# A change to a kernel

A Trainium2 kernel in raw Bass. Each change is traced through the code before it is run; then its result is given, and at the end why.

## The inputs

From the reference program:

~~~python
D_MODEL = 1024
BATCH = 1
SEQ = 256
DEPTH = 2
F32 = jnp.float32
DN_ALPHA = (2.0 * DEPTH) ** 0.25
DN_BETA = (8.0 * DEPTH) ** -0.25
LN_EPS = 1e-5
A_WIDTH = D_MODEL // 2
A_HEADS = 4
A_VDIM = A_WIDTH // A_HEADS
A_QKDIM = A_VDIM // 2
A_COLS = 3 * A_WIDTH
A_QBLOCK = 128
A_NORM_EPS = 1e-5
B_WIDTH = D_MODEL // 2
B_HEAD = 64
B_HEADS = B_WIDTH // B_HEAD
B_LORA_W = 64
B_LORA_A = 64
B_LORA_G = 128
B_COLS = 3 * B_WIDTH + B_LORA_W + B_LORA_A + B_LORA_G
B_SPLITS = (B_WIDTH, 2 * B_WIDTH, 3 * B_WIDTH, 3 * B_WIDTH + B_LORA_W, 3 * B_WIDTH + B_LORA_W + B_LORA_A)
B_LNX_EPS = 64e-5
C_DK = 128
C_DV = 128
C_KHEADS = D_MODEL // 128
C_VHEADS = 2 * C_KHEADS
C_QK_W = C_KHEADS * C_DK
C_V_W = C_VHEADS * C_DV
C_QKV_W = 2 * C_QK_W + C_V_W
C_COLS = C_QKV_W + C_V_W + 2 * C_VHEADS
C_SPLITS = (C_QKV_W, C_QKV_W + C_V_W, C_QKV_W + C_V_W + C_VHEADS)
C_CONV = 4
C_CHUNK = 64
C_NORM_EPS = 1e-6
N_EXPERTS = 64
TOP_K = 8
N_GROUPS = 8
TOPK_GROUPS = 4
ROUTE_SCALE = 2.5
~~~

## The kernel

This version passes the check below. Parts that the changes do not touch are left out, as marked.

~~~python
# ... lines 1 to 5 stand in the diff
F32 = mybir.dt.float32
F32R = mybir.dt.float32r
I32 = mybir.dt.int32
ALU = mybir.AluOpType
ACT = mybir.ActivationFunctionType
AX = mybir.AxisListType.X
P = 128
SEQ, D = 256, 1024
TT = SEQ // P
KT = D // P
# ... lines 16 to 27 left out
RING = 4
WIDE = 4096
NARROW = 2048
CH = WIDE // KT
C_ID, C_STRICT, C_INCL, C_ONES, C_TRIU = 0, 128, 256, 384, 512
# ... lines 33 to 35 left out
C_SEG = C_HALF + P
C_LOW = C_SEG + P
C_IOTA = C_LOW + P
C_G8 = C_IOTA + SLOTS
# ... lines 40 to 46 stand in the diff
    f = np.arange(P)[None, :]
    same = (p // 64) == (f // 64)
    c = np.zeros((P, C_END), np.float32)
    c[:, C_ID:C_ID + P] = p == f
    c[:, C_STRICT:C_STRICT + P] = same & (p < f)
    c[:, C_INCL:C_INCL + P] = same & (p <= f)
    c[:, C_ONES:C_ONES + P] = 1.0
# ... lines 54 to 71 left out
class Sems(dict):
# ... lines 73 to 75 left out
    def __missing__(self, name):
        self[name] = self.ctx.enter_context(self.nc.semaphore(name))
        return self[name]
def spread(ap, axis, shape):
    return ap.unsqueeze(axis).broadcast_to(shape)
def build_program(nc, a, out, stages=("M0", "E0", "M1", "E1")):
    with ExitStack() as ctx:
# ... lines 83 to 91 stand in the diff
        lnb = sb("ln_bias", [P, D])
# ... lines 93 to 105 stand in the diff
        def cm(col, n=P):
            return cst[:, col:col + n]
        def area(at, *dims, base=arena):
            n = int(np.prod(dims))
            v = base[:, at:at + n]
            names = "abcd"[:len(dims)]
            if len(dims) == 1:
                return v
            return v.rearrange(f"p ({' '.join(names)}) -> p {' '.join(names)}", **dict(zip(names, dims)))
# ... lines 115 to 150 left out
        wide_at, narrow_at = {}, {}
        nw = nn = 0
        for st in stages:
# ... lines 154 to 162 left out
        ROOT = {name: n + 1 for n, name in enumerate(x for st in stages for x in roots.get(st, []) + ["ln_" + st])}
        def inv_root(act, t, name):
            act.wait_ge(S["square_ready"], ROOT[name])
            nc.scalar.activation(t, t, ACT.Ln).then_inc(S["root_ready"], 1)
            act.wait_ge(S["root_ready"], 2 * ROOT[name] - 1)
            nc.scalar.activation(t, t, ACT.Exp, scale=-0.5).then_inc(S["root_ready"], 1)
        def w_load(n):
# ... lines 170 to 175 stand in the diff
        raw = area(0, 14, SEQ + 1)
# ... lines 177 to 196 stand in the diff
        ncols = area(small + 418, 8)
        lam2 = area(small + 426, 2)
        lam = area(small + 428, 1)
        smax = area(small + 429, 2, 4)
        ssum = area(small + 437, 2, 4)
        arms = area(small + 445, 4)
        bonus = area(small + 449, TT, 8)
# ... lines 204 to 211 left out
        N = [area(1024 * i, 4, SEQ, base=nflat) for i in range(8)]
# ... lines 213 to 226 left out
        def wv(n, w):
            return wide[:, n % RING, 0:KT * w].rearrange("p (k c) -> p k c", k=KT)
        def unit0(h):
            return (h % 2) * 4 + h // 2
        def m0_loads(sp, wide_chunk):
            w_in = a["l0_w_in"].rearrange("(p k) c -> p k c", k=KT)
            n = wide_at["M0"]
            for c in range(7):
                wide_chunk(n + c, w_in[:, :, c * CH:min((c + 1) * CH, 3328)])
            w_out = a["l0_w_out"].rearrange("(p k) c -> p k c", k=KT)
            for c in range(2):
# ... lines 238 to 243 stand in the diff
                           ).then_inc(S["mixer_in"], 16)
            pool.dma_start(ang, a["l0_a_norm_g"].partition_broadcast(P)).then_inc(S["mixer_in"], 16)
            pool.dma_start(lora[0:64, :], a["l0_b_w2"]).then_inc(S["mixer_in"], 16)
            pool.dma_start(lora[64:128, :], a["l0_b_a2"]).then_inc(S["mixer_in"], 16)
# ... lines 248 to 253 stand in the diff
        def solve_pool(pool, s, AT):
            pool.wait_ge(S["AT_ready"], s + 1)
            for lv in range(LEVELS):
                for b in range(4):
# ... lines 258 to 261 left out
                    nc.gpsimd.tensor_tensor(QT_of(s)[:, 4 * b:4 * b + 4, :], AT[:, 4 * b:4 * b + 4, 0:P],
                                            spread(cm(C_LVL + lv * P), 1, [P, 4, P]), ALU.mult).then_inc(S["QT_ready"], 1)
# ... lines 264 to 303 left out
        def solve_dve(dve, v, s):
# ... lines 305 to 313 left out
            for lv in range(1, LEVELS):
                for b in range(4):
                    blk = slice(4 * b, 4 * b + 4)
                    if lv < LEVELS - 1:
                        dve.wait_ge(S["XQX_done"], 16 * s + 4 * (lv - 1) + b + 1)
                        dve.wait_ge(S["X_ready"], 20 * s + 4 * (lv - 1) + b + 1)
                        v.tensor_tensor(X[:, blk, :], X[:, blk, :], ps[:, 4 + 2 * (b % 2), :].rearrange("p (u c) -> p u c", u=4),
                                        ALU.subtract).then_inc(S["X_ready"], 1)
                    dve.wait_ge(S["XQXT_done"], 20 * s + 4 * (lv - 1) + b + 1)
                    dve.wait_ge(S["XT_ready"], 24 * s + 4 * (lv - 1) + b + 1)
                    v.tensor_tensor(XT[:, blk, :], XT[:, blk, :], ps[:, 5 + 2 * (b % 2), :].rearrange("p (u c) -> p u c", u=4),
                                    ALU.subtract).then_inc(S["XT_ready"], 1)
        def m0_pe(pe):
# ... lines 327 to 349 stand in the diff
                    for c in range(2):
                        r = slice(64 * c, 64 * c + 64)
                        bank, col = (4 + 2 * c + h // 2, (h % 2) * kw) if qb else (4 + c, h * kw)
                        last = mm(ps[:, bank, col:col + kw], qkT[r, h, qb * P:(qb + 1) * P], qkT[r, 4 + h, 0:kw],
# ... lines 354 to 374 left out
            pe.wait_ge(S["unit_out"], 6)
# ... lines 376 to 389 left out
            pe.wait_ge(S["mixer_in"], M0_IN)
# ... lines 391 to 487 left out
            for b in range(4):
                tt, half = divmod(b, 2)
# ... lines 490 to 493 left out
            for h in range(2):
                n = base + 7 + h
                pe.wait_ge(*w_load(n))
                for tt in range(TT):
                    for kt in range(KT):
                        last = mm(ps[:, 2 * tt + h, :], xT[:, kt, tt * P:(tt + 1) * P], wv(n, CH)[:, kt, :],
                                  start=(kt == 0), stop=(kt == KT - 1))
                last.then_inc(S["wide_used"], 1)
                if h == 0:
                    continue
        def m0_act(act):
# ... lines 505 to 512 stand in the diff
                elif u < 6:
                    nc.scalar.copy(vA[:, :, (u - 4) * 256:(u - 3) * 256], src).then_inc(S["unit_out"], 1)
                else:
                    nc.scalar.copy(raw[:, 2 * (u - 6):2 * (u - 6) + 2, 1:SEQ + 1], src).then_inc(S["unit_out"], 1)
            def softmax_exp(qb):
                act.wait_ge(S["shifted"], 2 - qb)
                kw = (qb + 1) * P
                A_(sc[:, :, :, 0:kw], sc[:, :, :, 0:kw], ACT.Exp).then_inc(S["probs_ready"], 1)
# ... lines 521 to 523 left out
            A_(lam2, lam2, ACT.Exp).then_inc(S["scalar_step"], 1)
# ... lines 525 to 535 left out
            A_(mixT[0:64, 12, :], mixT[0:64, 12, :], ACT.Tanh).then_inc(S["scalar_step"], 1)
            A_(mixT[:, 13, :], mixT[:, 13, :], ACT.Exp, scale=-1.0).then_inc(S["scalar_step"], 1)
            act.wait_ge(S["vector_step"], STEP["ncols_ready"])
            for r in range(2):
                act.wait_ge(S["lora_done"], r + 1)
                for t in range(4):
                    A_(N[2 * r][:, t, :], ps[:, 4 + 2 * r + t // 2, (t % 2) * SEQ:(t % 2 + 1) * SEQ], ACT.Exp,
                       bias=ncols[:, 4 * r + t:4 * r + t + 1], scale=-1.0).then_inc(S["decay_exp"], 1)
            act.wait_ge(S["tensor_step"], STEP["g_done"])
            nc.scalar.copy(g_tm, ps[:, 0:2, :]).then_inc(S["scalar_step"], 1)
            inv_root(act, N[7], "kk")
            act.wait_ge(S["vector_step"], STEP["cum_ready"])
            A_(N[0], N[0], ACT.Exp, scale=-EM).then_inc(S["decays"], 1)
            A_(N[5], N[1], ACT.Exp, scale=-EM).then_inc(S["decays"], 1)
            act.wait_ge(S["decays"], 2)
            A_(N[1], N[1], ACT.Exp, scale=EM).then_inc(S["decays"], 1)
            act.wait_ge(S["tensor_step"], STEP["bonus_done"])
            nc.scalar.copy(bonus, ps[:, 4, 0:16].rearrange("p (t h) -> p t h", t=TT)).then_inc(S["scalar_step"], 1)
            for q in range(4):
                act.wait_ge(S["factors_turned"], 2 * q + 1)
                nc.scalar.copy(tm4[:, q, 0, :], ps[:, 2 * q, :]).then_inc(S["tm_a"], 1)
            act.wait_ge(S["tensor_step"], STEP["bv_done"])
            nc.scalar.copy(BV, ps[:, 0:2, :]).then_inc(S["scalar_step"], 1)
            solve_act(act, 0)
            act.wait_ge(S["tensor_step"], STEP["xk_done"])
            nc.scalar.copy(XKT, ps[:, 2:4, :].rearrange("p a (t c) -> p a t c", t=4)).then_inc(S["scalar_step"], 1)
# ... lines 562 to 566 left out
        def m0_dve(dve, v, link):
            ts_, tt_, stt = v.tensor_scalar, v.tensor_tensor, v.scalar_tensor_tensor
            def bc(c0, n=4):
                return spread(cols[:, c0:c0 + n], 2, [P, n, SEQ])
            def mix_unit(u):
                i = 2 * (u - 6)
                dve.wait_ge(S["unit_out"], u + 1)
# ... lines 574 to 602 left out
            def softmax_b(qb):
# ... lines 604 to 612 left out
                tt_(attn[:, :, 0:kw], sc[:, 0, :, 0:kw], sc[:, 1, :, 0:kw], ALU.subtract).then_inc(S["attn_ready"], 1)
            def attnT_out(qb):
                dve.wait_ge(S["attn_turned"], 2 - qb)
                if qb:
                    v.tensor_copy(attnT, ps[:, 6:8, :].rearrange("p b (h k c) -> p (b h) k c", h=2, k=2)).then_inc(S["attnT_ready"], 1)
# ... lines 618 to 681 left out
            tt_(N[6], N[6], bc(30), ALU.mult).then_inc(S["vector_step"], 1)
# ... lines 683 to 690 left out
            tt_(gammaT, N[4], N[1], ALU.mult).then_inc(S["vector_step"], 1)
            for q in range(4):
                dve.wait_ge(S["factors_turned"], 2 * q + 2)
                dve.wait_ge(S["tm_a"], q + 1)
                v.tensor_copy(tm4[:, q, 1, :], ps[:, 2 * q + 1, :]).then_inc(S["tm_ready"], 2)
# ... lines 696 to 739 left out
            ts_(gvar, gvar, 1.0 / 64, 64e-5, ALU.mult, ALU.add).then_inc(S["square_ready"], 1)
# ... lines 741 to 749 left out
            tt_(y_tok[:, :, 512:1024], Y2, g_tm, ALU.mult).then_inc(S["rwkv_out"], 1)
# ... lines 751 to 754 left out
            dve.wait_ge(S["wide_used"], RING + wide_at["M0"] + 9)
        M1_UNITS, VH, KH = 24, 16, 8
        qkF = area(0, 16, SEQ)
        yT16 = area(0, 16, SEQ)
        k_tm = area(4096, TT, KH, P)
# ... lines 760 to 763 left out
        craw = area(16384, 2, 2, SEQ + 4)
# ... lines 765 to 768 left out
        w_ba = area(0, KT, 32, base=lngf)
        ong = area(256, P, base=lngf)
        alog = area(384, VH, base=lngf)
        dtb = area(400, VH, base=lngf)
        beta = area(416, TT, VH, base=lngf)
        xa = area(448, TT, VH, base=lngf)
        ab = area(480, TT, VH, base=lngf)
        gg = area(512, TT, VH, base=lngf)
        gcs = area(544, TT, VH, base=lngf)
        eg = area(576, TT, VH, base=lngf)
        kd = area(608, TT, VH, base=lngf)
        bg = area(640, TT, VH, base=lngf)
        glb = area(672, 4, VH, base=lngf)
        wflat = wide[:, :, :].rearrange("p a b -> p (a b)")
        X1, XT1, T11, QT1, AT1, vb, kbg, Ed = (area(2048 * i, VH, P, base=wflat) for i in range(8))
# ... lines 784 to 789 stand in the diff
            w_in = a["l1_w_in"].rearrange("(p k) c -> p k c", k=KT)
            n = wide_at["M1"]
            for c in range(12):
                wide_chunk(n + c, w_in[:, :, c * CH:(c + 1) * CH])
            w_out = a["l1_w_out"].rearrange("(p k) c -> p k c", k=16)
            sp.wait_ge(S["uw_out"], 4)
            for c in range(4):
# ... lines 797 to 802 stand in the diff
            pool.dma_start(ccols, a["l1_conv_cols"].rearrange("p (t j) -> p t j", j=4)).then_inc(S["mixer_in"], 16)
            pool.dma_start(ong, a["l1_norm_g"].partition_broadcast(P)).then_inc(S["mixer_in"], 16)
# ... lines 805 to 812 stand in the diff
                for b in range(4):
                    TTg(Dr[:, 4 * b:4 * b + 4, :], spread(cm(C_SEG), 1, [P, 4, P]),
                        spread(gg[:, r, 4 * b:4 * b + 4], 2, [P, 4, P]), ALU.mult).then_inc(S["seg_ready"], 1)
                kk = spread(k_tm[:, r], 2, [P, KH, 2, P])
                pool.wait_ge(S["k_tm_ready"], 4)
                TTg(kbg.rearrange("p (h r) c -> p h r c", r=2), kk,
# ... lines 819 to 821 left out
                TTg(kdec.rearrange("p (h r) c -> p h r c", r=2), kk,
                    spread(kd[:, r, :].rearrange("p (h r) -> p h r", r=2), 3, [P, KH, 2, P]), ALU.mult).then_inc(S["kdec_ready"], 1)
                solve_pool(pool, SOLVE1 + r, AT1)
            pool.wait_ge(S["gdn_out"], 2)
        def m1_pe(pe):
# ... lines 827 to 859 stand in the diff
                        for hf in range(2):
                            for o in range(2):
                                c = 2 * tt + hf
                                last = mm(ps[64 * o:64 * o + 64, 7, (4 + c) * VH:(5 + c) * VH],
                                          cst[:, C_HALF + 64 * hf:C_HALF + 64 * hf + 64], gg[:, tt, :], start=True, stop=True)
# ... lines 865 to 874 left out
                if 10 <= u < 14:
                    b = u - 10
                    pe.wait_ge(S["sq_ready"], b + 1)
                    if b:
                        pe.wait_ge(S["square_ready"], ROOT[f"qk{b - 1}"])
# ... lines 880 to 886 stand in the diff
                    pe.wait_ge(S["qk_normed"], 3 + b)
                    if b:
                        pe.wait_ge(S["k_tm_ready"], 2)
                    for tt in range(TT):
                        for t in range(4):
                            last = tr(ps[:, 6 + tt, t * P:(t + 1) * P], qkF[:, 8 + 4 * b + t, tt * P:(tt + 1) * P], ident)
                        last.then_inc(S["k_turned"], 1)
            for r in range(2):
                tok = slice(r * P, (r + 1) * P)
                for b in range(4):
                    pe.wait_ge(S["seg_ready"], 4 * r + b + 1)
                    if r == 0:
                        pe.wait_ge(S["unit_out"], U0 + M1_UNITS)
# ... lines 900 to 903 left out
                if r == 0:
                    pe.wait_ge(S["k_tm_ready"], 4)
# ... lines 906 to 973 left out
            for j in range(4):
                n = base + 12 + j
                pe.wait_ge(*w_load(n))
                w4 = wide[:, n % RING, :].rearrange("p (k c) -> p k c", k=4)
                for tt in range(TT):
                    for h in range(2):
                        for k in range(4):
                            last = mm(ps[:, 2 * tt + h, :], yT16[:, 4 * j + k, tt * P:(tt + 1) * P], w4[:, k, h * 512:(h + 1) * 512],
                                      start=(j == 0 and k == 0), stop=(j == 3 and k == 3))
# ... lines 983 to 996 stand in the diff
                A_(dst, cacc[:, u % 2], ACT.Silu).then_inc(S["conv_act"], 1)
            def v_unit(u):
                act.wait_ge(S["v_turned"], u - 7)
# ... lines 1000 to 1013 stand in the diff
                    A_(z_tm[:, :, 2 * (u - 16):2 * (u - 16) + 2, :], ps[:, u % 4, :].rearrange("p (a b c) -> p a b c", a=TT, b=2),
                       ACT.Silu).then_inc(S["unit_out"], 1)
                if 1 <= u <= 16:
# ... lines 1017 to 1031 stand in the diff
                    A_(Ed[:, 4 * b:4 * b + 4, :], ps[:, b, :].rearrange("p (u c) -> p u c", u=4), ACT.Exp).then_inc(S["seg_exp"], 1)
                for b in range(4):
                    act.wait_ge(S["at_turned"], 4 * r + b + 1)
                    if r:
                        act.wait_ge(S["av_done"], 8)
                    nc.scalar.copy(aT_[:, 4 * b:4 * b + 4, :], ps[:, 4 + b, :].rearrange("p (u c) -> p u c", u=4)).then_inc(S["aT_out"], 1)
                solve_act(act, SOLVE1 + r)
                act.wait_ge(S["w1_done"], 4 * r + 4)
                nc.scalar.copy(wT, ps[:, 4:8, :].rearrange("p b (u c) -> p (b u) c", u=4)).then_inc(S["uw_out"], 1)
                inv_root(act, o_ms[:, r, :], f"gdn{r}")
            for i in (0, 2, 4, 6):
                tt, q = divmod(i, 4)
                act.wait_ge(S["outs_turned"], B4 + i + 1)
                nc.scalar.copy(yT16[:, 4 * q:4 * q + 4, tt * P:(tt + 1) * P], ps[:, i, :].rearrange("p (k t) -> p k t", k=4)
# ... lines 1046 to 1065 stand in the diff
                    dve.wait_ge(S["conv_act"], u - 1)
                elif u >= 10:
                    dve.wait_ge(S["v_turned"], u - 9)
                for j in range(4):
                    for t in range(2):
                        w = ccols[:, 2 * u + t, j:j + 1]
                        src = craw[:, u % 2, t, j:j + SEQ]
                        dst = cacc[:, u % 2, t, :]
                        if j == 0:
                            last = ts_(dst, src, w, None, ALU.mult)
                        else:
                            last = stt(out=dst, in0=src, scalar=w, in1=dst, op0=ALU.mult, op1=ALU.add)
# ... lines 1078 to 1109 stand in the diff
                    v.tensor_copy(k_tm[:, tt, 4 * b:4 * b + 4, :], ps[:, 6 + tt, :].rearrange("p (t c) -> p t c", t=4)
                                  ).then_inc(S["k_tm_ready"], 1)
            dve.wait_ge(S["qk_normed"], 4)
            dve.wait_ge(S["v_turned"], 8)
            dve.wait_ge(S["unit_out"], U0 + M1_UNITS)
            v.memset(St, 0.0).then_inc(S["state_ready"], 1)
# ... lines 1116 to 1123 stand in the diff
                    dve.wait_ge(S["seg_exp"], 4 * r + b + 1)
                    link(tt_(Ed[:, blk, :], Ed[:, blk, :], spread(cm(C_LOW), 1, [P, 4, P]), ALU.mult))
                dve.wait_ge(S["kkqk_done"], 2 * r + 2)
                for b in range(4):
                    blk = slice(4 * b, 4 * b + 4)
# ... lines 1129 to 1132 left out
                    tt_(A1[:, blk, :], A1[:, blk, :], spread(beta[:, r, blk], 2, [P, 4, P]), ALU.mult).then_inc(S["A_ready"], 1)
# ... lines 1134 to 1140 left out
                tt_(vb, v_tm[:, r], spread(beta[:, r, :], 2, [P, VH, P]), ALU.mult).then_inc(S["vb_ready"], 1)
# ... lines 1142 to 1147 left out
                for hf in range(2):
# ... lines 1149 to 1152 left out
                    for b in range(4):
                        blk = slice(4 * b, 4 * b + 4)
                        dve.wait_ge(S["wS_done"], 4 * c + b + 1)
                        tt_(vnew[rows, blk, :], u_[rows, blk, :], bank(b), ALU.subtract).then_inc(S["vnew_ready"], 1)
# ... lines 1157 to 1174 left out
                ts_(o_ms[:, r, :], o_ms[:, r, :], 1.0 / P, 1e-6, ALU.mult, ALU.add).then_inc(S["square_ready"], 1)
# ... lines 1176 to 1178 left out
                tt_(o, o, spread(o_ms[:, r, :], 2, [P, VH, P]), ALU.mult).then_inc(S["gdn_out"], 1)
# ... lines 1180 to 1184 left out
            dve.wait_ge(S["wide_used"], RING + wide_at["M1"] + 16)
# ... lines 1186 to 1192 left out
        def _(sp):
            sp.dma_start(x_tok[:, :, :], a["x"][0].rearrange("(t p) d -> p t d", p=P)).then_inc(S["x_in"], 16)
            sp.dma_start(cst[:, :], a["constants"]).then_inc(S["const_in"], 16)
            def wide_chunk(n, src):
                sp.wait_ge(S["wide_used"], n + 1)
                nk, w = src.shape[1:]
                dst = wide[:, n % RING, 0:nk * w].rearrange("p (k c) -> p k c", k=nk)
                for k0, k1 in ((0, nk // 4), (nk // 4, nk // 2), (nk // 2, nk)):
                    sp.dma_start(dst[:, k0:k1, :], src[:, k0:k1, :]).then_inc(w_load(n)[0], 16)
# ... lines 1202 to 1275 left out
        def _(pe):
            mm = nc.tensor.matmul
            def turn_x(i):
# ... lines 1279 to 1283 left out
                for b in range(4):
                    tt, half = divmod(b, 2)
                    for k in range(4):
                        kt = 4 * half + k
# ... lines 1288 to 1299 left out
            def expert_loop(o, iters, base, wide0, narrow0, k):
                q = S
                with pe.Fori(0, iters) as it:
                    pe.wait_ge(q[o + "onehot_ready"], it + (base + k + 1))
                    gather(o)
                    for p in range(2):
                        for e in range(2):
                            n = wide0 + 2 * p + e
                            pe.wait_ge(q[f"{o}wide_loaded{n % RING}"], it * 48 + 48 * (n // RING + 1))
                        for kt in range(KT):
                            if p == 0 and kt % 2 == 0:
                                pe.wait_ge(q[o + ("gathered_lo" if kt < 4 else "gathered_hi")], it * 2 + (2 * base + kt % 4 // 2 + 1))
                            for e in range(2):
                                last = mm(ps[64 * e:64 * e + 64, 4 + p, :], hTe[:, p, kt, 64 * e:64 * e + 64],
                                          gu_view((wide0 + 2 * p + e) % RING, kt), start=(kt == 0), stop=(kt == KT - 1))
                                if kt == KT - 1:
                                    last.then_inc(q[o + ("wide_used" if e == 0 else "gate_up_done")], 1)
                                if (p, kt, e) == (1, 0, 0):
                                    last.then_inc(q[o + "wide_used"], 1)
# ... lines 1319 to 1325 left out
                    for p in range(2):
                        def turn_pair(p):
                            pe.wait_ge(q[o + "act_ready"], it * 2 + (2 * base + p + 1))
                            for j in range(2):
                                t = nc.tensor.transpose(ps[:, 4 + p, j * P:(1 + j) * P], act_tok[:, p, j::2], ident)
                                if (p, j) == (0, 0):
                                    t.then_inc(q[o + "wide_used"], 1)
# ... lines 1333 to 1336 left out
                        for e in range(2):
                            n = narrow0 + 2 * p + e
                            pe.wait_ge(q[f"{o}narrow_loaded{n % RING}"], it * 16 + 16 * (n // RING + 1))
# ... lines 1340 to 1363 left out
            pe.sem_inc(S["wide_used"], RING)
            pe.sem_inc(S["narrow_used"], RING)
            for i, st in enumerate(stages):
                turn_x(i)
                pe.wait_ge(S["xT_ready"], 4 * (i + 1))
# ... lines 1369 to 1379 left out
                pe.wait_ge(*w_load(n))
# ... lines 1381 to 1391 left out
                mm(ps[:, 5, 2 * NE:3 * NE], cm(C_ONES), sel[:, 1, :], start=False, stop=True).then_inc(S["ranks_done"], 1)
                pe.wait_ge(S["shared_act"], k + 1)
                pe.wait_ge(*n_load(m))
                for tt in range(TT):
                    for h in range(2):
                        for j in range(2):
# ... lines 1398 to 1400 left out
                            if (tt, h, j) == (1, 1, 0):
                                last.then_inc(S["wide_used"], 1)
# ... lines 1403 to 1407 left out
                with pe.If(many > SLOTS):
                    o = "over_"
                    pe.sem_inc(S[o + "wide_used"], RING)
                    pe.sem_inc(S[o + "narrow_used"], RING)
                    expert_loop(o, O_ITERS, 0, 0, 0, 0)
# ... lines 1413 to 1418 stand in the diff
                    nc.scalar.copy(xT[:, 4 * half:4 * half + 4, tt * P:(tt + 1) * P],
                                   ps[:, 4 + b, :].rearrange("p (k t) -> p k t", k=4)).then_inc(S["xT_ready"], 1)
            def expert_loop(o, iters, base):
                with act.Fori(0, iters) as it:
                    for b in range(2):
                        act.wait_ge(S[o + "gathered"], it * 4 + (4 * base + b + 1))
                        nc.scalar.copy(hTe[:, :, 2 * b:2 * b + 2, :].rearrange("p q k s -> p k q s"),
# ... lines 1426 to 1453 left out
        def _(dve):
            v = nc.vector
            order = [0]
            def link(ins):
                order[0] += 1
# ... lines 1459 to 1464 stand in the diff
                    v.tensor_copy(xT[:, 4 * half:4 * half + 4, tt * P:(tt + 1) * P],
                                  ps[:, 4 + b, :].rearrange("p (k t) -> p k t", k=4)).then_inc(S["xT_ready"], 1)
            def layer_norm(i):
                for tt in range(TT):
# ... lines 1469 to 1477 left out
                v.tensor_scalar(rstd[:, :], mv[:, :, 1], LN_EPS, None, ALU.add).then_inc(S["square_ready"], 1)
                dve.wait_ge(S["root_ready"], 2 * ROOT["ln_" + stages[i]])
# ... lines 1480 to 1495 left out
            def expert_loop(o, iters, base, col0, k):
                one_hots(o, col0)
                gated(o, col0, base + k + 1)
                with dve.Fori(0, iters) as it:
# ... lines 1500 to 1518 left out
                    def y_out(p, h):
                        dve.wait_ge(S[o + "y_lo"], it * 4 + (4 * base + 2 * p + h + 1))
                        v.tensor_tensor(y_parts[:, p, 1, h * 512:(h + 1) * 512], ps[:, 6 + h, :],
                                        y_parts[:, p, 0, h * 512:(h + 1) * 512].bitcast(F32), ALU.subtract).then_inc(S[o + "y_hi"], 1)
# ... lines 1523 to 1617 left out
~~~

## The check

Each version is built for the chip and then run in the instruction-level simulator with its race detector on. The run must end, and the outputs must be finite and agree with the reference within bounds. A version can fail by a data race, a semaphore race, a deadlock, NaN or inf, wrong values, a read of memory that it has not written, or a refusal by the build. The simulator fills memory that was never written with NaN and refuses most reads of bytes that still belong to an earlier tile. The race detector takes semaphore waits and drains, with what follows from them, as order. Queue order serves between TensorE's matmuls and transposes, except in the row-tile case below; on another engine it does not order a compute instruction's write after an earlier compute instruction's read, whatever the distance. It also counts as data races, when nothing orders them, two engines on one PSUM bank and 32-partition quadrant, reads included; two matmuls from different row tiles of one tiling mode into one bank and quadrant; and two Pool instructions in which different Q7 cores both read or both write the same 16 partitions, the cores being counted from each operand's start partition. A wait on an engine's compute instruction covers its earlier compute instructions. Most reads of SBUF or PSUM bytes last written under another tensor's name are refused, padding included.

## Change 1, to the kernel above

~~~diff
--- before.py
+++ after.py
@@ -1,5 +1,5 @@
 import math
-from contextlib import ExitStack
+from contextlib import ExitStack, contextmanager
 import numpy as np
 import concourse.bass as bass
 from concourse import mybir
@@ -40,7 +40,9 @@
 C_HEAD = C_G8 + NG * NG
 C_END = C_HEAD + 32
 SLOPES = [2.0 ** (-8.0 * (i + 1) / 4) for i in range(4)]
-MIX_ARENA = 20000
+MIX_ARENA = 20016
+XL1_AT = 14336
+XL0_AT, XL0B_AT = 7184, 18448
 N_M = {"M0": 9, "M1": 16}
 def constants():
     p = np.arange(P)[:, None]
@@ -83,9 +85,22 @@
         S = Sems(nc, ctx)
         def sb(name, shape, dt=F32):
             return ctx.enter_context(nc.sbuf_tensor(name, shape, dt))
+        under = []
+        @contextmanager
+        def aliases():
+            with ExitStack() as stack:
+                under.append(stack)
+                yield
+                under.pop()
+        def rounded(name, *dims, dt=F32R):
+            return under[-1].enter_context(nc.sbuf_tensor(name, [P, *dims], dt))
         wide = sb("wide_ring", [P, RING, WIDE])
+        with aliases():
+            w_parts = rounded("w_parts", 2, 2, KT, 256)
         narrow = sb("narrow_ring", [P, RING, NARROW])
         x_tok = sb("x_tok", [P, TT, D])
+        with aliases():
+            xT_hi = rounded("xT_high", KT, SEQ)
         xT = sb("xT", [P, KT, SEQ])
         cst = sb("constants_sb", [P, C_END])
         lng = sb("ln_gain", [P, D])
@@ -93,13 +108,19 @@
         stats = sb("ln_stats", [P, TT, 2, 6])
         mv = sb("ln_mean_var", [P, TT, 2])
         rstd = sb("ln_rstd", [P, TT])
-        with ExitStack() as under:
-            def rounded(name, *dims):
-                return under.enter_context(nc.sbuf_tensor(name, [P, *dims], F32R))
+        with aliases():
             h_parts = rounded("h_parts", TT, 2, KT, P)
             oh = rounded("one_hots", TT, EPI, SLOTS)
             ohT = rounded("one_hots_turned", 2, SEQ)
             y_parts = rounded("y_parts", 2, 2, D)
+        with aliases():
+            rounded("below_xT_low_1", XL1_AT, dt=F32)
+            xT_lo1 = rounded("xT_low_1", KT, SEQ)
+        with aliases():
+            rounded("below_xT_low_0a", XL0_AT, dt=F32)
+            xT_lo0a = rounded("xT_low_0a", KT // 2, SEQ)
+            rounded("below_xT_low_0b", XL0B_AT - XL0_AT - KT // 2 * SEQ, dt=F32)
+            xT_lo0b = rounded("xT_low_0b", KT // 2, SEQ)
         arena = sb("arena", [P, MIX_ARENA])
         ps = ctx.enter_context(nc.psum_tensor("ps", [P, 8, 512], F32))
         ident = cst[:, C_ID:C_ID + P]
@@ -170,6 +191,51 @@
             return S[f"wide_loaded{n % RING}"], 48 * (n // RING + 1)
         def n_load(n):
             return S[f"narrow_loaded{n % RING}"], 16 * (n // RING + 1)
+        mixers = [st for st in stages if st[0] == "M"]
+        W0 = {st: 13 * mixers.index(st) for st in mixers}
+        X0 = {st: 4 * mixers.index(st) for st in mixers}
+        UNITS = {"M0": 13, "M1": 24}
+        def x_low(st, kt):
+            if st == "M1":
+                return xT_lo1[:, kt]
+            return (xT_lo0a if kt < 4 else xT_lo0b)[:, kt % 4]
+        def x_low4(st, half):
+            if st == "M1":
+                return xT_lo1[:, 4 * half:4 * half + 4]
+            return (xT_lo0b if half else xT_lo0a)[:, :]
+        def unit_weights(st, u):
+            n = wide_at[st] + u // 2
+            w = 256 if (st, u) == ("M0", 12) else CH
+            return n, wide[:, n % RING, 0:KT * w].rearrange("p (k c) -> p k c", k=KT)[:, :, (u % 2) * 256:(u % 2) * 256 + 256]
+        def split_high(act, st, u):
+            n, w = unit_weights(st, u)
+            act.wait_ge(*w_load(n))
+            if u >= 2:
+                act.wait_ge(S["unit_done"], W0[st] + u - 1)
+            nc.scalar.copy(w_parts[:, u % 2, 0], w).then_inc(S["w_high"], 1)
+        def split_low(eng, ns, st, u):
+            n, w = unit_weights(st, u)
+            eng.wait_ge(S["w_high"], W0[st] + u + 1)
+            ns.tensor_tensor(w_parts[:, u % 2, 1], w, w_parts[:, u % 2, 0].bitcast(F32), ALU.subtract).then_inc(S[f"w_low{u % 2}"], 1)
+        def project(pe, st, u, token_major):
+            pe.wait_ge(S["w_high"], W0[st] + u + 1)
+            if u >= 4:
+                pe.wait_ge(S["unit_out"], W0[st] + u - 3)
+            wp = w_parts[:, u % 2]
+            for half in range(2):
+                tok = slice(half * P, (half + 1) * P)
+                for n in range(3 * KT):
+                    kt, part = (n // 2, n % 2) if n < 2 * KT else (n - 2 * KT, 0)
+                    wt = wp[:, 0 if n < 2 * KT else 1, kt]
+                    xt = x_low(st, kt) if part else xT_hi[:, kt]
+                    if (half, n) == (0, 2 * KT):
+                        before = (W0[st] + 1 - u % 2) // 2
+                        pe.wait_ge(S[f"w_low{u % 2}"], before + u // 2 + 1)
+                    lhsT, rhs = (xt[:, tok], wt) if token_major else (wt[:, tok], xt)
+                    last = nc.tensor.matmul(ps[:, u % 4, half * 256:(half + 1) * 256], lhsT, rhs, start=(n == 0), stop=(n == 3 * KT - 1))
+                    if (half, n) == (0, 2 * KT) and (u % 2 or u == UNITS[st] - 1):
+                        last.then_inc(S["wide_used"], 1)
+            last.then_inc(S["unit_done"], 1)
         def gu_view(slot, kt):
             return wide[:, slot, :].rearrange("p (g k f) -> p k g f", g=2, k=KT)[:, kt, :, :]
         M0_UNITS = 13
@@ -177,20 +243,20 @@
         mixT = area(3600, 14, SEQ)
         at_ = area(0, 16, 2 * P)
         bt_ = area(4096, 16, 2 * P)
-        KR = area(8192, 4, 2, SEQ)
-        betaT = area(10240, 4, SEQ)
-        gammaT = area(11264, 4, SEQ)
-        tm4 = area(12288, 4, TT, 512)
+        KR = area(8208, 4, 2, SEQ)
+        betaT = area(10256, 4, SEQ)
+        gammaT = area(11280, 4, SEQ)
+        tm4 = area(12304, 4, TT, 512)
         beta_tm, gamma_tm, V_tm, kappa_tm = (tm4[:, i] for i in range(4))
-        y_tok = area(16384, TT, D)
-        g_tm = area(18432, TT, 512)
-        qkT = area(8192, 8, SEQ)
-        vA = area(10240, TT, 512)
-        alibi = area(11264, 4, SEQ)
-        sc = area(12288, 2, 4, SEQ)
-        attn = area(14336, 4, SEQ)
-        attnT = area(15360, 4, 2, P)
-        small = 19456
+        y_tok = area(16400, TT, D)
+        g_tm = area(18448, TT, 512)
+        qkT = area(8208, 8, SEQ)
+        vA = area(10256, TT, 512)
+        alibi = area(11280, 4, SEQ)
+        sc = area(12304, 2, 4, SEQ)
+        attn = area(14352, 4, SEQ)
+        attnT = area(15376, 4, 2, P)
+        small = 19472
         cols = area(small, 34)
         al = area(small + 34, 4, 64)
         ang = area(small + 290, P)
@@ -238,6 +304,7 @@
                 wide_chunk(n + 7 + c, w_out[:, :, c * CH:(c + 1) * CH])
             sp.wait_ge(S["rwkv_out"], 1)
         def m0_params(pool):
+            split_low(pool, nc.gpsimd, "M0", 0)
             pool.dma_start(cols, a["l0_b_cols"]).then_inc(S["mixer_in"], 16)
             pool.dma_start(alibi, a["alibi"].rearrange("p (h k) -> p h k", h=4)).then_inc(S["mixer_in"], 16)
             pool.dma_start(al, a["l0_a_lambda"].rearrange("a b -> (a b)").partition_broadcast(P).rearrange("p (a b) -> p a b", a=4)
@@ -248,6 +315,8 @@
             pool.dma_start(g2_sb, a["l0_b_g2"]).then_inc(S["mixer_in"], 16)
             pool.dma_start(lnxg, a["l0_b_lnx_g"].partition_broadcast(P)).then_inc(S["mixer_in"], 16)
             pool.dma_start(lnxb, a["l0_b_lnx_b"].partition_broadcast(P)).then_inc(S["mixer_in"], 16)
+            for u in range(1, M0_UNITS):
+                split_low(pool, nc.gpsimd, "M0", u)
             solve_pool(pool, 0, at_)
             pool.wait_ge(S["rwkv_out"], 1)
         M0_IN = 16 * 9
@@ -327,23 +396,7 @@
             mm = nc.tensor.matmul
             base = wide_at["M0"]
             def unit(u):
-                n = base + u // 2
-                w = CH if n < base + 6 else 256
-                if u % 2 == 0:
-                    pe.wait_ge(*w_load(n))
-                if u >= 4:
-                    pe.wait_ge(S["unit_out"], u - 3)
-                wc = wv(n, w)
-                off = (u % 2) * 256
-                for half in range(2):
-                    for kt in range(KT):
-                        if u in (4, 5):
-                            last = mm(ps[:, u % 4, half * 256:(half + 1) * 256], xT[:, kt, half * P:(half + 1) * P],
-                                      wc[:, kt, off:off + 256], start=(kt == 0), stop=(kt == KT - 1))
-                        else:
-                            last = mm(ps[:, u % 4, half * 256:(half + 1) * 256], wc[:, kt, off + half * P:off + (half + 1) * P],
-                                      xT[:, kt, :], start=(kt == 0), stop=(kt == KT - 1))
-                last.then_inc(S["unit_done"], 1)
+                project(pe, "M0", u, u in (4, 5))
             def scores(qb):
                 kw = (qb + 1) * P
                 for h in range(4):
@@ -505,8 +558,8 @@
             A_ = nc.scalar.activation
             def unit_out(u):
                 act.wait_ge(S["unit_done"], u + 1)
-                if u % 2 or u == M0_UNITS - 1:
-                    act.sem_inc(S["wide_used"], 1)
+                if u + 2 < M0_UNITS:
+                    split_high(act, "M0", u + 2)
                 src = ps[:, u % 4, :].rearrange("p (t c) -> p t c", t=2)
                 if u < 4:
                     nc.scalar.mul(qkT[:, 2 * u:2 * u + 2, :], src, 0.125 if u < 2 else 1.0).then_inc(S["unit_out"], 1)
@@ -784,6 +837,12 @@
         Dr, A1, at1 = X1, XT1, T11
         u_, wT, kdec, vnew = (area(2048 * i, VH, P, base=nflat) for i in range(4))
         M1_IN = 16 * 5
+        xF = area(6144, KT, SEQ)
+        def squares(b):
+            return area(4096 + 1024 * (b % 2), 4, SEQ)
+        def norms(b):
+            return area(11264 + 2048 * (b % 2), 4, SEQ)
+        GSTEP = {name: n + 1 for n, name in enumerate(("craw_zero", "gates_ready", "kd_ready", "vnew_zero"))}
         had = 1 if "M0" in stages else 0
         U0, P0, B3, B4 = 13 * had, M0_IN * had, 3 * had, 4 * had
         def m1_loads(sp, wide_chunk):
@@ -797,6 +856,8 @@
                 wide_chunk(n + 12 + c, w_out[:, 4 * c:4 * c + 4, :])
             sp.wait_ge(S["gdn_out"], 2)
         def m1_params(pool):
+            split_low(pool, nc.gpsimd, "M1", 0)
+            split_low(pool, nc.gpsimd, "M1", 1)
             if len(stages) > 1 and stages[0] != "M1":
                 pool.wait_ge(S["ln_done"], stages.index("M1"))
             pool.dma_start(w_ba, a["l1_w_in"].rearrange("(p k) c -> p k c", k=KT)[:, :, 6144:6176]).then_inc(S["mixer_in"], 16)
@@ -805,8 +866,13 @@
             pool.dma_start(alog, a["l1_a_log"].partition_broadcast(P)).then_inc(S["mixer_in"], 16)
             pool.dma_start(dtb, a["l1_dt_bias"].partition_broadcast(P)).then_inc(S["mixer_in"], 16)
             TTg = nc.gpsimd.tensor_tensor
+            split_low(pool, nc.gpsimd, "M1", 2)
+            pool.wait_ge(S["xT_ready"], 4 * (stages.index("M1") + 1))
+            TTg(xF, xT_hi[:, :, :].bitcast(F32), xT_lo1[:, :, :].bitcast(F32), ALU.add).then_inc(S["x_high"], 1)
+            for u in range(4, M1_UNITS, 2):
+                split_low(pool, nc.gpsimd, "M1", u)
             for r in range(2):
-                pool.wait_ge(S["gates_ready"], 1)
+                pool.wait_ge(S["gdn_step"], GSTEP["gates_ready"])
                 pool.wait_ge(S["unit_out"], U0 + M1_UNITS)
                 if r:
                     pool.wait_ge(S["uw_out"], 2)
@@ -827,33 +893,18 @@
             mm = nc.tensor.matmul
             tr = nc.tensor.transpose
             base = wide_at["M1"]
-            pe.wait_ge(S["mixer_in"], P0 + M1_IN)
-            for tt in range(TT):
-                for kt in range(KT):
-                    last = mm(ps[:, 5, tt * 32:(tt + 1) * 32], xT[:, kt, tt * P:(tt + 1) * P], w_ba[:, kt, :],
-                              start=(kt == 0), stop=(kt == KT - 1))
-            last.then_inc(S["ba_done"], 1)
-            def unit(u):
-                n = base + u // 2
-                if u % 2 == 0:
-                    pe.wait_ge(*w_load(n))
-                if u >= 4:
-                    pe.wait_ge(S["unit_out"], U0 + u - 3)
-                wc = wv(n, CH)
-                off = (u % 2) * 256
-                for half in range(2):
-                    for kt in range(KT):
-                        if u >= 16:
-                            last = mm(ps[:, u % 4, half * 256:(half + 1) * 256], xT[:, kt, half * P:(half + 1) * P],
-                                      wc[:, kt, off:off + 256], start=(kt == 0), stop=(kt == KT - 1))
-                        else:
-                            last = mm(ps[:, u % 4, half * 256:(half + 1) * 256], wc[:, kt, off + half * P:off + (half + 1) * P],
-                                      xT[:, kt, :], start=(kt == 0), stop=(kt == KT - 1))
-                last.then_inc(S["unit_done"], 1)
             for u in range(M1_UNITS):
-                unit(u)
-                if u == 1:
-                    pe.wait_ge(S["gates_ready"], 1)
+                project(pe, "M1", u, u >= 16)
+                if u == 3:
+                    pe.wait_ge(S["mixer_in"], P0 + M1_IN)
+                    pe.wait_ge(S["x_high"], X0["M1"] + 5)
+                    for tt in range(TT):
+                        for kt in range(KT):
+                            last = mm(ps[:, 5, tt * 32:(tt + 1) * 32], xF[:, kt, tt * P:(tt + 1) * P], w_ba[:, kt, :],
+                                      start=(kt == 0), stop=(kt == KT - 1))
+                    last.then_inc(S["ba_done"], 1)
+                if u == 5:
+                    pe.wait_ge(S["gdn_step"], GSTEP["gates_ready"])
                     for tt in range(TT):
                         mm(ps[:, 7, tt * VH:(tt + 1) * VH], cm(C_INCL), gg[:, tt, :], start=True, stop=True)
                         mm(ps[:, 7, (2 + tt) * VH:(3 + tt) * VH], cm(C_HALF), gg[:, tt, :], start=True, stop=True)
@@ -880,7 +931,7 @@
                     else:
                         pe.wait_ge(S["gsums_out"], 3)
                     for t in range(4):
-                        last = mm(ps[:, 6 + t // 2, (t % 2) * SEQ:(t % 2 + 1) * SEQ], cm(C_ONES), N[b][:, t, :], start=True, stop=True)
+                        last = mm(ps[:, 6 + t // 2, (t % 2) * SEQ:(t % 2 + 1) * SEQ], cm(C_ONES), squares(b)[:, t, :], start=True, stop=True)
                     last.then_inc(S["ss_done"], 1)
                 if u in (18, 20):
                     b = (u - 18) // 2
@@ -983,14 +1034,15 @@
                 last.then_inc(S["wide_used"], 1)
         def m1_act(act):
             A_ = nc.scalar.activation
-            act.wait_ge(S["ba_done"], 1)
-            ba = ps[:, 5, 0:64].rearrange("p (t c) -> p t c", t=TT)
-            A_(beta, ba[:, :, 0:VH], ACT.Exp, scale=-1.0).then_inc(S["beta_exp"], 1)
-            A_(alog, alog, ACT.Exp).then_inc(S["beta_exp"], 1)
-            act.wait_ge(S["abs_ready"], 1)
-            A_(ab, ab, ACT.Exp, scale=-1.0).then_inc(S["abs_exp"], 1)
-            act.wait_ge(S["abs_ready"], 2)
-            A_(ab, ab, ACT.Ln).then_inc(S["abs_exp"], 1)
+            def gates():
+                act.wait_ge(S["ba_done"], 1)
+                ba = ps[:, 5, 0:64].rearrange("p (t c) -> p t c", t=TT)
+                A_(beta, ba[:, :, 0:VH], ACT.Exp, scale=-1.0).then_inc(S["beta_exp"], 1)
+                A_(alog, alog, ACT.Exp).then_inc(S["beta_exp"], 1)
+                act.wait_ge(S["abs_ready"], 1)
+                A_(ab, ab, ACT.Exp, scale=-1.0).then_inc(S["abs_exp"], 1)
+                act.wait_ge(S["abs_ready"], 2)
+                A_(ab, ab, ACT.Ln).then_inc(S["abs_exp"], 1)
             def silu_unit(u):
                 act.wait_ge(S["conv_done"], u + 1)
                 dst = qkF[:, 2 * u:2 * u + 2, :] if u < 8 else cacc[:, u % 2]
@@ -1000,14 +1052,18 @@
                 nc.scalar.copy(v_tm[:, :, 2 * (u - 8):2 * (u - 8) + 2, :],
                                ps[:, 4 + u % 2, :].rearrange("p (a b c) -> p a b c", a=TT, b=2)).then_inc(S["v_out"], 1)
             for u in range(M1_UNITS):
+                if u == 4:
+                    gates()
                 act.wait_ge(S["unit_done"], U0 + u + 1)
-                if u % 2:
-                    act.sem_inc(S["wide_used"], 1)
+                if u + 2 < M1_UNITS:
+                    split_high(act, "M1", u + 2)
+                if u == 20:
+                    act.wait_ge(S["qk_normed"], 4)
                 if u < 16:
                     if u >= 2:
                         act.wait_ge(S["conv_done"], u - 1)
                     else:
-                        act.wait_ge(S["craw_zero"], 1)
+                        act.wait_ge(S["gdn_step"], GSTEP["craw_zero"])
                     nc.scalar.copy(craw[:, u % 2, :, 3:SEQ + 3], ps[:, u % 4, :].rearrange("p (t c) -> p t c", t=2)
                                    ).then_inc(S["unit_out"], 1)
                 else:
@@ -1017,15 +1073,15 @@
                     silu_unit(u - 1)
                 if 10 <= u <= 17:
                     v_unit(u - 2)
-                if u == 2:
+                if u == 6:
                     act.wait_ge(S["gsums_done"], 1)
                     A_(eg, ps[:, 7, 0:2 * VH].rearrange("p (t h) -> p t h", t=TT), ACT.Exp).then_inc(S["gsums_out"], 1)
                     A_(glb, ps[:, 7, 4 * VH:8 * VH].rearrange("p (t h) -> p t h", t=4), ACT.Exp).then_inc(S["gsums_out"], 1)
-                    act.wait_ge(S["kd_ready"], 1)
+                    act.wait_ge(S["gdn_step"], GSTEP["kd_ready"])
                     A_(kd, kd, ACT.Exp).then_inc(S["kd_exp"], 1)
                 if 12 <= u < 16:
                     b = u - 12
-                    inv_root(act, N[4 + b], f"qk{b}")
+                    inv_root(act, norms(b), f"qk{b}")
             for r in range(2):
                 for b in range(4):
                     act.wait_ge(S["dsum_done"], 4 * r + b + 1)
@@ -1046,20 +1102,21 @@
                                ).then_inc(S["outsT_ready"], 1)
         def m1_dve(dve, v, link):
             ts_, tt_, stt = v.tensor_scalar, v.tensor_tensor, v.scalar_tensor_tensor
-            v.memset(craw[:, :, :, 0:3], 0.0).then_inc(S["craw_zero"], 1)
-            dve.wait_ge(S["mixer_in"], P0 + M1_IN)
-            dve.wait_ge(S["ba_done"], 1)
-            dve.wait_ge(S["beta_exp"], 2)
-            link(tt_(xa, ps[:, 5, 0:64].rearrange("p (t c) -> p t c", t=TT)[:, :, VH:2 * VH], spread(dtb, 1, [P, TT, VH]), ALU.add))
-            link(ts_(ab, xa, -1.0, None, ALU.mult))
-            tt_(ab, ab, xa, ALU.max).then_inc(S["abs_ready"], 1)
-            dve.wait_ge(S["abs_exp"], 1)
-            ts_(ab, ab, 1.0, None, ALU.add).then_inc(S["abs_ready"], 1)
-            link(ts_(beta, beta, 1.0, None, ALU.add))
-            link(v.reciprocal(beta, beta))
-            dve.wait_ge(S["abs_exp"], 2)
-            link(stt(out=gg, in0=xa, scalar=0.0, in1=ab, op0=ALU.max, op1=ALU.add))
-            stt(out=gg, in0=gg, scalar=-1.0, in1=spread(alog, 1, [P, TT, VH]), op0=ALU.mult, op1=ALU.mult).then_inc(S["gates_ready"], 1)
+            v.memset(craw[:, :, :, 0:3], 0.0).then_inc(S["gdn_step"], 1)
+            def gates():
+                dve.wait_ge(S["mixer_in"], P0 + M1_IN)
+                dve.wait_ge(S["ba_done"], 1)
+                dve.wait_ge(S["beta_exp"], 2)
+                link(tt_(xa, ps[:, 5, 0:64].rearrange("p (t c) -> p t c", t=TT)[:, :, VH:2 * VH], spread(dtb, 1, [P, TT, VH]), ALU.add))
+                link(ts_(ab, xa, -1.0, None, ALU.mult))
+                tt_(ab, ab, xa, ALU.max).then_inc(S["abs_ready"], 1)
+                dve.wait_ge(S["abs_exp"], 1)
+                ts_(ab, ab, 1.0, None, ALU.add).then_inc(S["abs_ready"], 1)
+                link(ts_(beta, beta, 1.0, None, ALU.add))
+                link(v.reciprocal(beta, beta))
+                dve.wait_ge(S["abs_exp"], 2)
+                link(stt(out=gg, in0=xa, scalar=0.0, in1=ab, op0=ALU.max, op1=ALU.add))
+                stt(out=gg, in0=gg, scalar=-1.0, in1=spread(alog, 1, [P, TT, VH]), op0=ALU.mult, op1=ALU.mult).then_inc(S["gdn_step"], 1)
             def conv(u):
                 dve.wait_ge(S["unit_out"], U0 + u + 1)
                 if 2 <= u < 10:
@@ -1078,32 +1135,40 @@
                         if (j, t) != (3, 1):
                             link(last)
                 last.then_inc(S["conv_done"], 1)
-            for u in range(17):
+            for u in range(22):
+                if u % 2:
+                    split_low(dve, v, "M1", u + 2)
+                if u == 4:
+                    gates()
                 if u < 16:
                     conv(u)
-                if u == 2:
+                if u == 6:
                     dve.wait_ge(S["gsums_done"], 1)
                     dve.wait_ge(S["gsums_out"], 2)
                     link(v.tensor_copy(gcs, ps[:, 7, 0:2 * VH].rearrange("p (t h) -> p t h", t=TT)))
-                    tt_(kd, ps[:, 7, 2 * VH:4 * VH].rearrange("p (t h) -> p t h", t=TT), gcs, ALU.subtract).then_inc(S["kd_ready"], 1)
+                    tt_(kd, ps[:, 7, 2 * VH:4 * VH].rearrange("p (t h) -> p t h", t=TT), gcs, ALU.subtract).then_inc(S["gdn_step"], 1)
                     link(tt_(bg, beta, eg, ALU.mult))
-                    dve.wait_ge(S["kd_ready"], 1)
+                    dve.wait_ge(S["gdn_step"], GSTEP["kd_ready"])
                     v.engine_nop().then_inc(S["gsums_out"], 1)
                 if 9 <= u < 13:
                     b = u - 9
                     dve.wait_ge(S["conv_act"], 2 * b + 2)
+                    if b >= 2:
+                        dve.wait_ge(S["ss_done"], b - 1)
                     q4 = qkF[:, 4 * b:4 * b + 4, :]
-                    tt_(N[b], q4, q4, ALU.mult).then_inc(S["sq_ready"], 1)
-                if 11 <= u < 15:
-                    b = u - 11
-                    dve.wait_ge(S["ss_done"], b + 1)
-                    ts_(N[4 + b], ps[:, 6:8, :].rearrange("p b (t c) -> p (b t) c", t=2), 1e-6, float(P) if b < 2 else 1.0,
-                        ALU.add, ALU.mult).then_inc(S["square_ready"], 1)
+                    tt_(squares(b), q4, q4, ALU.mult).then_inc(S["sq_ready"], 1)
                 if 12 < u < 17:
                     b = u - 13
                     dve.wait_ge(S["root_ready"], 2 * ROOT[f"qk{b}"])
                     q4 = qkF[:, 4 * b:4 * b + 4, :]
-                    tt_(q4, q4, N[4 + b], ALU.mult).then_inc(S["qk_normed"], 1)
+                    tt_(q4, q4, norms(b), ALU.mult).then_inc(S["qk_normed"], 1)
+                if 11 <= u < 15:
+                    b = u - 11
+                    dve.wait_ge(S["ss_done"], b + 1)
+                    if b >= 2:
+                        dve.wait_ge(S["qk_normed"], b - 1)
+                    ts_(norms(b), ps[:, 6:8, :].rearrange("p b (t c) -> p (b t) c", t=2), 1e-6, float(P) if b < 2 else 1.0,
+                        ALU.add, ALU.mult).then_inc(S["square_ready"], 1)
             for b in range(2):
                 for tt in range(TT):
                     dve.wait_ge(S["k_turned"], 2 * b + tt + 1)
@@ -1116,8 +1181,8 @@
             for _ in range(3):
                 dve.wait_ge(S["state_ready"], B4 + 1)
                 v.engine_nop().then_inc(S["state_ready"], 1)
-            v.memset(vnew, 0.0).then_inc(S["vnew_zero"], 1)
-            dve.wait_ge(S["vnew_zero"], 1)
+            v.memset(vnew, 0.0).then_inc(S["gdn_step"], 1)
+            dve.wait_ge(S["gdn_step"], GSTEP["vnew_zero"])
             for r in range(2):
                 for b in range(4):
                     blk = slice(4 * b, 4 * b + 4)
@@ -1413,6 +1478,16 @@
         @block.scalar
         def _(act):
             def turn_x(i):
+                st = stages[i]
+                if st[0] == "M":
+                    split_high(act, st, 0)
+                    split_high(act, st, 1)
+                    for b in range(4):
+                        act.wait_ge(S["x_turned"], 4 * i + b + 1)
+                        tt, half = divmod(b, 2)
+                        nc.scalar.copy(xT_hi[:, 4 * half:4 * half + 4, tt * P:(tt + 1) * P],
+                                       ps[:, 4 + b, :].rearrange("p (k t) -> p k t", k=4)).then_inc(S["x_high"], 1)
+                    return
                 for b in (0, 2):
                     act.wait_ge(S["x_turned"], 4 * i + b + 1)
                     tt, half = divmod(b, 2)
@@ -1459,6 +1534,15 @@
                 ins.then_inc(S["dve_order"], 1)
                 dve.wait_ge(S["dve_order"], order[0])
             def turn_x(i):
+                st = stages[i]
+                if st[0] == "M":
+                    for b in range(4):
+                        dve.wait_ge(S["x_high"], X0[st] + b + 1)
+                        tt, half = divmod(b, 2)
+                        tok = slice(tt * P, (tt + 1) * P)
+                        v.tensor_tensor(x_low4(st, half)[:, :, tok], ps[:, 4 + b, :].rearrange("p (k t) -> p k t", k=4),
+                                        xT_hi[:, 4 * half:4 * half + 4, tok].bitcast(F32), ALU.subtract).then_inc(S["xT_ready"], 1)
+                    return
                 for b in (1, 3):
                     dve.wait_ge(S["x_turned"], 4 * i + b + 1)
                     tt, half = divmod(b, 2)
~~~

### Trace

1. The diff, hunk by hunk.
 - Imports: `contextmanager` added. Constants: `MIX_ARENA` 20000 to 20016; `XL1_AT` 14336, `XL0_AT` 7184, `XL0B_AT` 18448.
 - Allocation: `aliases()` scopes place `w_parts` (F32R) before `narrow`, `xT_hi` before `xT`, and `xT_lo1`, `xT_lo0a`, `xT_lo0b` before `arena`.
 - Helpers: `split_high` (ScalarE), `split_low` (Pool or VectorE), `project` (TensorE); semaphores `w_high`, `w_low0`, `w_low1`, `x_high`.
 - M0: arena views shift by 16; Pool gets 13 `split_low`; `unit` becomes `project`; ScalarE issues `split_high(u+2)`.
 - M1: `xF`, `squares`, `norms`; `gdn_step` replaces `craw_zero`, `gates_ready`, `kd_ready`, `vnew_zero`; gates move to u == 4; low splits are divided between Pool and VectorE.
 - `turn_x`: for mixers ScalarE writes `xT_hi` and VectorE writes `xT_lo`.

2. Allocation. `w_parts` has 2·2·8·256 = 8192 floats. Its scope closes without keeping the space, so the bytes overlap what follows: `narrow` is 4·2048 = 8192 floats, an exact match. `xT_hi` has 8·256 = 2048 floats, equal to `xT`. `h_parts` and its group already overlap the arena in the passing code. `xT_lo1` covers 14336..16384 of the arena. `xT_lo0a` covers 7184..8208, and the filler 18448−7184−1024 = 10240 puts `xT_lo0b` at 18448..19472. Growth is 16 floats, 64 bytes per partition.

3. Is M0's arena consistent? `mixT` ends at 3600+3584 = 7184, where `xT_lo0a` begins; that ends at 8208, where `qkT` begins. `xT_lo0b` lies on `g_tm` (18448..19472), and `small` starts at 19472. `at_`/`bt_` reach 8192 and so overlap `xT_lo0a`, but they belong to the solve after projection. `g_tm` is copied after `g_done`, long after the units. The 16 floats 8192..8208 close the gap.

4. Are `w_parts` and `narrow` live together? Narrow loads are gated by `narrow_used`; the SP/Pool queue lines that issue them are left out. PE's initial `pe.sem_inc(S["narrow_used"], RING)` comes before `for i, st in enumerate(stages)`. If the narrow loads wait only on `narrow_used`, the first RING of them land at kernel start in the bytes of `w_parts`. Which queue issues them, and after what, stands in lines 1202 to 1275. The printed `m0_loads` ends with `sp.wait_ge(S["rwkv_out"], 1)` and `m0_params` with `pool.wait_ge(S["rwkv_out"], 1)`; likewise `gdn_out` in M1. Those waits hold both queues until `rwkv_out` or `gdn_out`, so expert loads follow the mixer's units in stage order. By `rwkv_out` all units are done. For M1 after E0, `split_high` must follow E0's narrow reads: ScalarE waits on `w_load(n)` for `wide_at["M1"]`, whose load waited `wide_used >= n+1`, and the narrow reads precede PE's later increments only partly. Does a closing order exist? E0's last narrow use on PE follows its last wide use, so the wide wait alone does not cover it for slots freed earlier.

5. Following that: in `turn_x`, `split_high(act, st, 0)` runs before `act.wait_ge(S["x_turned"], ...)`. ScalarE's own queue reaches it after its E0 work. The wait is on a load of M1's first wide chunk. That load needs `wide_used >= n+1`, which E0's wide slots give, and the fourth wide slot of an iteration is released at turn_pair (0,0), before the down matmuls that read `narrow`. So the wide load does not order `w_parts[:,0]` after the narrow reads of the last iteration. ScalarE's remaining E0 work is in the left-out lines 1426 to 1453. `y_out` on VectorE waits `y_lo`, presumably ScalarE's write of `y_parts[:, p, 0]` from PSUM 6+h after the down matmuls. A wait on the last down matmul covers earlier PE instructions, narrow reads included. The names point to ScalarE writing y_lo, so this closes as far as printed lines go. The overflow branch on ScalarE and VectorE lies in left-out lines.

6. The ring semaphores. `wide_used` in M0: previously ScalarE increased it per odd unit; now PE does at n == 2·KT, half 0. By then PE has waited `w_low{u%2}`, which follows the low split's read of `w`, and through `w_high` the high one. For odd u the release needs the even unit's reads too: PE waited for its low earlier. Unit 12 also releases (u == UNITS−1): 7 releases for 7 chunks, matching `wide_at + 7`.

7. `w_low` counts. For M0 the units of parity 0 number 7, of parity 1 six. At M1, W0 = 13: before = (13+1−0)//2 = 7 for even and (13+1−1)//2 = 6 for odd. These match. M1 lows: Pool does 0, 1, 2, then 4, 6, ..., 22; VectorE at odd u in 1..21 does 3, 5, ..., 23. All 24 are covered. Parity 1 has unit 1 from Pool and 3 from VectorE. Can a wait be met by either? The wait for unit 1 is at 7; VectorE's increment for 3 waits `w_high >= 13+4`, and `split_high(3)` waits `unit_done >= 13+2`, i.e. unit 1 done after its own wait. Ordered.

8. Deadlock test at the start. `split_high(u+2)` in ScalarE follows `unit_done` u+1; inside, `unit_done >= W0+u+1` for the same unit. Good. `project` u=4 waits `unit_out >= W0+1`. In M1, ScalarE at u == 4 calls `gates()` waiting `ba_done`; PE emits that after unit 3, needing `x_high` 5 from Pool and the `mixer_in` DMAs. Pool: low 0, 1, wait `ln_done`, DMAs, low 2, `xF`. Low 2 needs `split_high(2)` at ScalarE u=0, present. Low 3 comes from VectorE at u=1, before conv(1). `split_high(4)` needs ScalarE u=2, fine. PE u=5 waits `gates_ready` after project 5; project 4 needs `w_high` 5 given at ScalarE u=2, and project 5 at u=3. Its low 5 is on VectorE at u=3. All precede gates at 4.

9. The single `x_high`: ScalarE increments four per mixer, Pool one for M1. X0["M1"] = 4, waits 5..8 from VectorE, PE waits 9. Pool waits `xT_ready >= 4*(i+1)` first, so the fifth follows. `project` waits no `xT_ready` itself, but PE does `pe.wait_ge(S["xT_ready"], 4 * (i + 1))` after `turn_x`; VectorE's waits follow each `x_high`. Closed.

10. M1 areas. `xF` 6144..8192 overlaps the rest of `v_tm` territory (k_tm 4096..6144). `squares` 4096..6144 is `k_tm`, written after `qk_normed`; the `k_tm` write waits `k_turned`, whose PE order follows all `ss_done`. `norms` 11264..15360 overlaps `xT_lo1` from 14336: b odd covers 13312..14336, and b even 11264..12288; area length 1024 makes the end 14336 exactly. `z_tm` lines are hidden, but ScalarE waits `qk_normed >= 4` at u == 20, i.e. z at 11264 or above. `v_tm` at 6144 first written at u=10 after `ba_done`.

11. The q/k chain. VectorE at u=13: qk b=0 precedes `norms(2)`, whose wait `qk_normed >= 1` closes. At u=11 `squares(2)` waits `ss_done >= 1`. PE's `ss` for b is at u=10+b with `square_ready` of b−1; ScalarE `inv_root(b)` at u=12+b. PE unit 13 waits `unit_out` of unit 9. VectorE u=11 waits `ss_done` 1, PE after unit 10, needing low 10 from Pool. VectorE u=12's `ss_done` 2 sits after PE unit 11, low 11 from VectorE u=9. At u=13 VectorE low 15 needs `split_high(15)` at ScalarE u=13, before which `inv_root(0)` ran at u=12 on ready data. ScalarE u=13 needs unit 13 done: low 13 at VectorE u=11. VectorE u=14 `ss_done` 4 needs PE unit 13. At u=15 low 17 needs ScalarE u=15, after `inv_root(2)`, whose norms come at VectorE u=13. Closed. At u=21, low 23 needs ScalarE u=21, after `qk_normed` 4 at VectorE u=16. Closed.

12. `gdn_step` order: 1 `craw_zero`, 2 gates, 3 kd, 4 vnew, all VectorE; single writer with chain waits. `craw` memset at 16384 sits above `xT_lo1`'s end. F32R operands are rounded by writers; `.bitcast(F32)` reads keep the tensor name. Pool's `split_low` reads and writes SBUF only.

13. Forecast: no printed line breaks. The riskiest access is `w_parts` over `narrow` at M1's start, closed by ScalarE's own E0 waits as far as visible. A pass is expected, with a race there as the alternative.

Verdict before the run: it passes the check (chance of passing: 66 in 100).

### Result

The version failed with a data race.

~~~text
RaceCondition: Single-core race (core 0)
READ(arena) without proper synchronization with prior op WRITE(arena) that updates mixer_in to 176, but this READ only waited on mixer_in >= 144. The prior op is SDMA packets on SWDGE queue 0 (qPoolDynamic) engines 0,1,2,3,4,5,6,7,8,9,10,11,12,13,14,15 (#16 on engine 0).
Prior Instruction I-695 :  PL DMACopy out=[dt.float32@arena_set+18448:[[20016, 128], [1, 128]]] in=[dt.float32@in_l1_conv_cols_set:[[128, 128], [1, 128]]] queue=qPoolDynamic mode=Copy oob_is_err=True cce_op=AluOpType.bypass single_packet=False ant_dge_precooked=False  update:S[mixer_in]+=16
Current Instruction I-7222 : DVE TensorScalarPtr wait:S[unit_out]>=14 out=[dt.float32@arena_set+17424:[[20016, 128], [1, 256]]] in=[dt.float32@arena_set+16384:[[20016, 128], [1, 256]], dt.float32@arena_set+18448:[[20016, 128], [1, 1]]] op0=AluOpType.mult reverse0=False op1=AluOpType.bypass reverse1=False apply_transpose=False is_tensor_scalar_addr=False is_scalar_tensor_tensor=False is_tensor_tensor_scan=False negate_second_output=False  update:S[dve_order]++1
~~~

## Trying a fix

No step found this. The message pairs I-695, Pool's DMA of `l1_conv_cols` into arena columns 18448 onwards (`ccols`), which takes `mixer_in` to 176, with I-7222, a VectorE multiply that takes its per-partition scalar there. VectorE had waited only for 144, the M0 total; M1 needs P0 + M1_IN = 144 + 80 = 224. Before the change, `m1_dve` waited for 224 ahead of every `conv`. The hunk that put that wait inside `gates()`, called at u == 4, leaves `conv(0)` to `conv(3)` with only `unit_out`, which says nothing of this DMA. A repair must put the wait ahead of `conv(0)`; the place after the `craw` memset also covers `gates()`. ScalarE reads `alog` behind `ba_done`, for which TensorE waits 224, so that reader needs no change.

~~~diff
--- before.py
+++ after.py
@@ -1104,6 +1104,6 @@
             ts_, tt_, stt = v.tensor_scalar, v.tensor_tensor, v.scalar_tensor_tensor
             v.memset(craw[:, :, :, 0:3], 0.0).then_inc(S["gdn_step"], 1)
+            dve.wait_ge(S["mixer_in"], P0 + M1_IN)
             def gates():
-                dve.wait_ge(S["mixer_in"], P0 + M1_IN)
                 dve.wait_ge(S["ba_done"], 1)
                 dve.wait_ge(S["beta_exp"], 2)
~~~

The wait for 224 now precedes every read of `ccols` on VectorE and still precedes `gates()`. It cannot deadlock: Pool issues these DMAs after low splits 0 and 1, which need only ScalarE's high splits from `turn_x`, and after `ln_done`, and none of these needs a VectorE step of M1. No count or space changes. The remaining risk is a second race that this one hid, most likely in the shared bytes of `w_parts` and `narrow`. Chance of passing: 80 in 100.

The patched version deadlocked.

~~~text
DeadlockException: Deadlock detected!
simulate(): machine quiescent with 36 timeline(s) still parked — deadlock:
  core 0 I-355: parked on SemWait { wait: SyncWait { sync_type: semaphore, id: 142, ant_name: Some("uw_out"), wait_mode: sem_ge_imm, wait_value: Some(4), wait_reg: None }, receive_overhead_ns: 0 }
  core 0 I-3880: parked on DeviceAcquire { device: Engine { engine: PE, component: WAIT_STAGE }, role: OTHER, parts: DeviceParts { mask: 65535, mode: 0 } }
  core 0 I-3880: parked on SemWait { wait: SyncWait { sync_type: semaphore, id: 160, ant_name: Some("k_tm_ready"), wait_mode: sem_ge_imm, wait_value: Some(2), wait_reg: None }, receive_overhead_ns: 29 }
  core 0 I-3881: parked on DeviceAcquire { device: Engine { engine: PE, component: WAIT_STAGE }, role: OTHER, parts: DeviceParts { mask: 65535, mode: 0 } }
[cut]
~~~

### A second try, on top of the first

The race of the first try is gone; a deadlock that it hid now shows. The message, cut after four lines, parks TensorE at `k_tm_ready` for 2, the wait of the block at u == 20 with b = 1. VectorE's first two `k_tm` copies follow its loop, now 22 long, whose last turn runs `split_low` for unit 23. That waits for `w_high` from `split_high` of unit 23, which ScalarE issues at u == 21 after `unit_done` of unit 21; TensorE projects unit 21 only after its block. VectorE and TensorE thus wait on each other. The change from 17 turns to 22 set it off. With VectorE's turns, which carry the splits, left as they are, the block must follow unit 21: at u == 22 it does.

~~~diff
--- before.py
+++ after.py
@@ -934,6 +934,6 @@
                         last = mm(ps[:, 6 + t // 2, (t % 2) * SEQ:(t % 2 + 1) * SEQ], cm(C_ONES), squares(b)[:, t, :], start=True, stop=True)
                     last.then_inc(S["ss_done"], 1)
-                if u in (18, 20):
-                    b = (u - 18) // 2
+                if u in (18, 22):
+                    b = (u - 18) // 4
                     pe.wait_ge(S["qk_normed"], 3 + b)
                     if b:
~~~

At u == 22 unit 21 is done, so ScalarE issues the high split of unit 23, VectorE ends its loop and copies the first two `k_tm` blocks, whose turns TensorE made at u == 18. TensorE then turns b = 1 and goes on to unit 23, whose low split is already due. Counts of `k_turned` and `k_tm_ready` stay, and banks 6 and 7 keep their waits. A later race in left-out lines, or wrong values, remains the risk. Chance of passing: 75 in 100.

The patched version passed the check.

The runs confirm both causes: the first patch ended the race, and with the second added the version passes in the simulator; it was not run on a chip. No run tested the second hunk alone. It cures the deadlock: the second key block is turned after unit 22, not unit 20. By the printed waits the block could also stay at u == 20 if VectorE copied the first key block in its loop just before its last low split. The first try's "only `unit_out`" is inexact: `conv(2)` and `conv(3)` also wait for `conv_act`, and the low splits in turns 1 and 3 for `w_high`, but none of these waits covers the DMA.

## Why change 1 failed

By the Trainium skill's DMA page, only the full semaphore count shows that data has landed, so a chip could use stale coefficients in `conv`. Before the change the wait after the `craw` memset protected them; `unit_out` cannot, for unit 0 needs only Pool work issued before the DMAs.

The second rule: no wait may depend on work queued behind it. The old 17-turn loop held no weight splits.

The trace in hindsight. No step visited `ccols`. Step 1 noted that the gates "move to u == 4" without listing the wait that moved with them, and step 8 followed `mixer_in` only to TensorE and the start of the gates. Neither asked what else on VectorE the wait protected; the printed line `w = ccols[:, 2 * u + t, j:j + 1]` and the Pool DMA into `ccols` showed another reader.

Step 11 is also false: "At u=21, low 23 needs ScalarE u=21, after `qk_normed` 4 at VectorE u=16. Closed." It left out TensorE's `pe.wait_ge(S["k_tm_ready"], 2)` ahead of unit 21. The cycle was on printed lines; the patched version moves that block behind unit 22.

Step 5's closing rests on the names of left-out lines, and step 10's on addresses of `v_tm` and `z_tm` that are not printed. Step 10 also says that `norms` spans 11264..15360 and overlaps `xT_lo1`; by its own later figures `norms` ends at 14336, where `xT_lo1` begins, so they do not overlap. Step 13's "no printed line breaks" is false, since both faults stand on printed lines.

To carry over. When a wait moves into a later helper, list every access it used to order, on that engine and on those that wait for it, here the reads of `ccols` as well as of the gate inputs. When an engine's loop gains waits, check that what other engines need from the code after the loop is not required for those waits to be met.
